# A change to a kernel

A Trainium2 kernel in Tile. Each change is traced through the code before it is run; then its result is given, and at the end why.

## The inputs

From the reference program:

~~~python
D_MODEL = 1024
BATCH = 1
SEQ = 512
DEPTH = 1
DEC_BATCH = 1
DEC_SEQ = 256
PAST_LEN = 128
DA_HEADS = 4
DA_HEAD_DIM = 64
DA_V_DIM = 2 * DA_HEAD_DIM
DA_WIDTH = DA_HEADS * DA_V_DIM
Q_BLOCK = 128
T5_BUCKETS = 32
T5_MAX_DIST = 128
GRID_W = 64
NA_HEADS = 8
NA_HEAD_DIM = 64
NA_WIDTH = NA_HEADS * NA_HEAD_DIM
NA_ROWS_MAX = 8
NA_COLS = 16
SPLIT_SIZES = (
    DA_HEADS * 2 * DA_HEAD_DIM,
    DA_HEADS * 2 * DA_HEAD_DIM,
    DA_WIDTH,
    DA_WIDTH,
    NA_WIDTH,
    NA_WIDTH,
    NA_WIDTH,
    NA_WIDTH,
    2 * D_MODEL,
)
IN_WIDTH = 4 * DA_WIDTH + 4 * NA_WIDTH + 2 * D_MODEL
NORM_EPS = 1e-6
SUBLN_EPS = 1e-5
kernel_name = "gated_diffattn_natten_encoder"
_drawn_inputs = setup_inputs
def setup_inputs(seed: int = 0) -> dict:
    key = jax.random.key(seed)
    ks = jax.random.split(key, 15)
    def nrm(k, shape, scale):
        return jax.random.normal(k, shape, jnp.float32) * scale
    return {
        "x_prompt": nrm(ks[0], (BATCH, SEQ, D_MODEL), 1.0),
        "x_sample": nrm(ks[1], (DEC_BATCH, DEC_SEQ, D_MODEL), 1.0),
        "t5_rel_bias": nrm(ks[2], (T5_BUCKETS, DA_HEADS), 0.5),
        "pre_norm_w": 1.0 + nrm(ks[3], (DEPTH, D_MODEL), 0.05),
        "post_norm_w": 1.0 + nrm(ks[4], (DEPTH, D_MODEL), 0.05),
        "w_in": nrm(ks[5], (DEPTH, D_MODEL, IN_WIDTH), D_MODEL ** -0.5),
        "lambda_q1": nrm(ks[6], (DEPTH, DA_HEAD_DIM), 0.1),
        "lambda_k1": nrm(ks[7], (DEPTH, DA_HEAD_DIM), 0.1),
        "lambda_q2": nrm(ks[8], (DEPTH, DA_HEAD_DIM), 0.1),
        "lambda_k2": nrm(ks[9], (DEPTH, DA_HEAD_DIM), 0.1),
        "subln_w": 1.0 + nrm(ks[10], (DEPTH, DA_V_DIM), 0.05),
        "na_rpb": nrm(ks[11], (DEPTH, NA_HEADS, 2 * NA_ROWS_MAX - 1, 2 * NA_COLS - 1), 0.5),
        "w_o_diff": nrm(ks[12], (DEPTH, DA_WIDTH, D_MODEL), DA_WIDTH ** -0.5),
        "w_o_na": nrm(ks[13], (DEPTH, NA_WIDTH, D_MODEL), NA_WIDTH ** -0.5),
        "w_out": nrm(ks[14], (DEPTH, D_MODEL, D_MODEL), D_MODEL ** -0.5),
    }
def setup_inputs(seed=0):
    import zlib
    import numpy as np
    out = dict(_drawn_inputs(seed))
    spreads = {}
    factors = {'lambda_q1': 3.009, 'lambda_k2': 8.0}
    for name, (base, spread) in spreads.items():
        noise = np.random.default_rng([zlib.crc32(name.encode()), seed]).standard_normal(out[name].shape)
        drawn = base * np.exp(spread * noise) if base else spread * noise
        out[name] = jnp.asarray(drawn.astype(out[name].dtype))
    for name, factor in factors.items():
        out[name] = (out[name] * factor).astype(out[name].dtype)
    return out
~~~

## The kernel

This version passes the check below.

~~~python
from contextlib import ExitStack
import numpy as np
import concourse.bass as bass
import concourse.tile as tile
from concourse import mybir
from concourse.bass_utils import run_bass_kernel_spmd
from concourse.masks import make_identity
F32 = mybir.dt.float32
F32R = mybir.dt.float32r
BF16 = mybir.dt.bfloat16
AF = mybir.ActivationFunctionType
ALU = mybir.AluOpType
P = 128
D = 1024
KT = 8
NP, NS = 512, 256
NT = NP + NS
TT = NT // P
HN = NT // 2
MASKED = -1.0e30
WARM = 9
LAT = dict(st=6.5, tv=2.0, vo=7.0, ss=2.0, s2=4.0, ks=9.0)
def _bucket(rel):
    n = abs(rel)
    b = n if n < 8 else 8 + sum(n >= s for s in (12, 16, 23, 32, 46, 64, 91))
    return b + (16 if rel > 0 else 0)
def _bias_tables(t5, rpb):
    def grid(shape):
        return [a.reshape(-1) for a in np.indices(shape)]
    a = []
    for rows, far in ((8, 48), (4, 32)):
        cq, rq = (x[:, None] for x in grid((P // rows, rows)))
        j, rk = grid((64 + far, rows))
        rel = (rk - rq) * 64 + j - far - cq
        a.append(np.moveaxis(t5[np.vectorize(_bucket)(rel)], -1, 0))
    b = np.full((8, P, 4, 256), MASKED, np.float32)
    def put(kind, own, dr, dc):
        for h in range(8):
            b[h, :, kind][own] = rpb[h][dr[own] + 7, dc[own] + 15]
    def wide(q, k):
        return np.broadcast_arrays(*[x[:, None] for x in q], *[x[None, :] for x in k])
    ci, rq, cj, rk = wide(grid((16, 8)), grid((32, 8)))
    put(0, (cj >= ci) & (cj < ci + 16), rk - rq, cj - ci - 8)
    e, ci, rq, f, cj, rk = wide(grid((2, 8, 8)), grid((2, 16, 8)))
    put(1, e == f, rk - rq, cj + 48 * f - ci - 56 * e)
    for t in range(2):
        ci, rq, cj, rk = wide(grid((32, 4)), grid((64, 4)))
        ci = ci + 32 * t
        start = np.clip(ci - 8, 0, 48)
        put(2 + t, (cj >= start) & (cj < start + 16), rk - rq, cj - ci)
    b = b.reshape(4, 2, P, 4, 256).transpose(0, 2, 3, 1, 4)
    return np.concatenate(a, axis=2), b.reshape(4, P, 2048)
def _ap(t, off, dims):
    return bass.AP(tensor=t.tensor, offset=t.offset + off, ap=[t.ap[0]] + dims)
def encoder(ctx, tc, xT, x_p, x_s, wv, wt, wo, wout, pre_w, post_w, subln, biasA, biasB,
            lams, y_p, y_s):
    nc = tc.nc
    def mm(*a, **k):
        return tc.keep_in_program_order(nc.tensor.matmul(*a, **k))
    def transpose(*a):
        return tc.keep_in_program_order(nc.tensor.transpose(*a))
    def pool(name, stack=ctx, side="left", **kw):
        return stack.enter_context(tc.tile_pool(name=name, side=side, **kw))
    const = pool("const", bufs=1)
    wpool = pool("wpool", bufs=3)
    hT_ctx = ctx.enter_context(ExitStack())
    hpool = pool("hpool", hT_ctx, bufs=1)
    vB_ctx = ctx.enter_context(ExitStack())
    vBpool = pool("vBpool", vB_ctx, bufs=1)
    vA_ctx = ctx.enter_context(ExitStack())
    vApool = pool("vApool", vA_ctx, bufs=1)
    dps = pool("dps", bufs=4, space=bass.MemoryType.PSUM)
    sps = pool("sps", bufs=2, space=bass.MemoryType.PSUM)
    tps = pool("tps", bufs=2, space=bass.MemoryType.PSUM)
    dpool = pool("dram", bufs=1, space=bass.MemoryType.DRAM)
    def dense_tile(nm):
        return dps.tile([P, 512], F32, tag="d", name=nm)
    def sc_tile(nm):
        return sps.tile([P, 512], F32, tag="s", name=nm)
    def tp_tile(nm):
        return tps.tile([P, 512], F32, tag="t", name=nm)
    prew = const.tile([P, KT], F32, name="prew")
    nc.sync.dma_start(prew, pre_w)
    st = ctx.enter_context(ExitStack())
    spool = pool("start", st, side="right", bufs=1)
    warm = spool.tile([P, 512], BF16, name="warm")
    nc.vector.memset(warm, 0.0)
    warm_ps = tp_tile("warm_ps")
    for _ in range(WARM):
        mm(warm_ps, warm[:, 0:P], warm, start=True, stop=True)
    warm_s = const.tile([P, 1], F32, name="warm_s")
    nc.scalar.copy(warm_s, warm[:, 0:1])
    ident = const.tile([P, P], F32, name="ident")
    make_identity(nc, ident)
    mhalf = const.tile([P, TT], F32, name="mhalf")
    nc.vector.memset(mhalf, -0.5)
    def load_raw(src, nm):
        raw = wpool.tile([P, 512], F32, tag="raw", bufs=6, name=nm)
        nc.sync.dma_start(raw, src)
        return raw
    def split(raw, nm, dst=None, bufs=3):
        hi = (dst or wpool).tile([P, 512], F32R, tag="hi", bufs=bufs, name=nm + "h")
        lo = (dst or wpool).tile([P, 512], F32R, tag="lo", bufs=bufs, name=nm + "l")
        split_to(hi, lo, raw)
        return hi, lo
    def load_w(src, nm, dst=None, bufs=3):
        return split(load_raw(src, nm), nm, dst, bufs)
    def split_to(hi, lo, src):
        nc.scalar.copy(hi, src)
        nc.vector.tensor_tensor(lo, src, hi.bitcast(F32), ALU.subtract)
    def tok_rows(xp, xs, j):
        if j < 4:
            return bass.AP(tensor=xp.tensor, offset=xp.offset + 16 * j * D,
                           ap=[[D, 16], [64 * D, 8], [1, D]])
        return bass.AP(tensor=xs.tensor, offset=xs.offset + 32 * (j - 4) * D,
                       ap=[[D, 32], [64 * D, 4], [1, D]])
    xk = [spool.tile([P, NT], F32, name=f"x{k}") for k in range(KT)]
    def sp_dma(*a):
        tc.keep_in_program_order(nc.sync.dma_start(*a))
    def start_loads(k):
        first = slice(0, NT if k else NT // 2)
        sp_dma(xk[k][:, first], xT[:, k, first])
        raws[k] = wpool.tile([P, 512], F32, tag="raw", bufs=6, name=f"wv{k}")
        if k < 2:
            nc.scalar.dma_start(raws[k], wv[k])
        else:
            sp_dma(raws[k], wv[k])
        if k == 0:
            sp_dma(xk[k][:, NT // 2:], xT[:, k, NT // 2:])
        if k >= 2:
            xn.append(spool.tile([P, D], F32, tag="xn", bufs=3, name=f"xn{k}"))
            sp_dma(xn[-1], tok_rows(x_p, x_s, k - 2))
    raws, xn = {}, []
    for k in range(4):
        start_loads(k)
    vA = [vApool.tile([P, 512], F32, name=f"vA{j}") for j in range(TT)]
    vB = [vBpool.tile([P, 512], F32, name=f"vB{j}") for j in range(TT)]
    ssq = spool.tile([P, TT], F32, name="ssq")
    rstd = const.tile([P, TT], F32, name="rstd")
    xp_hl = []
    def h_pair(tag, nm, n=NT):
        return (hpool.tile([P, n], F32R, tag="h" + tag, name="h" + nm),
                hpool.tile([P, n], F32R, tag="l" + tag, name="l" + nm))
    def xprep(k):
        hi, lo = h_pair(f"{k}", f"p{k}")
        xp_hl.append((hi, lo))
        n = NT if k else NT // 2
        for f in [slice(a, a + n) for a in range(0, NT, n)]:
            nc.scalar.activation(hi[:, f], xk[k][:, f], AF.Copy, scale=prew[:, k:k + 1])
            nc.vector.scalar_tensor_tensor(lo[:, f], xk[k][:, f], prew[:, k:k + 1],
                                           hi[:, f].bitcast(F32), ALU.mult, ALU.subtract)
    def v_psum(nm):
        return [dense_tile(f"{nm}d{i}") for i in range(4)] + [sc_tile(f"{nm}s{i}") for i in range(2)]
    def n_mms(out, xh, xl, whi, wlo, first, last, by_part=False):
        terms = ((xh, whi, first, False), (xh, wlo, False, False), (xl, whi, False, last))
        todo = [(j, o, t) for j, o in out for t in range(3)]
        for j, o, t in sorted(todo, key=lambda x: x[2]) if by_part else todo:
            x, w, a, z = terms[t]
            mm(o, x[:, j * P:(j + 1) * P], w, start=a, stop=z)
    def rstd_rows():
        ms = spool.tile([P, TT], F32, name="ms")
        nc.vector.tensor_scalar(ms, ssq, 1.0 / D, 1e-6, ALU.mult, ALU.add)
        nc.gpsimd.tensor_tensor(rstd, ms, mhalf, ALU.pow)
        ones = spool.tile([P, P], F32, name="ones")
        nc.vector.memset(ones, 1.0)
        diag = spool.tile([P, TT, P], F32, tag="ty", bufs=4, name="diag")
        rp = [tp_tile("rp0"), tp_tile("rp1")]
        for j in range(TT):
            nc.vector.tensor_scalar(diag[:, j], ident, rstd[:, j:j + 1], None, ALU.mult)
            mm(rp[j // 4][:, (j % 4) * P:(j % 4 + 1) * P], ones, diag[:, j],
               start=True, stop=True)
        nc.vector.tensor_copy(rb[:, 0:NP], rp[0])
        nc.vector.tensor_copy(rb[:, NP:NT], rp[1][:, 0:NS])
    va_ps = v_psum("va")
    rb = spool.tile([P, NT], F32, name="rb")
    for k in range(KT):
        xprep(k)
        w = split(raws[k], f"wv{k}")
        if k + 4 < KT:
            start_loads(k + 4)
        if k >= 2:
            nc.scalar.activation(xn[k - 2], xn[k - 2], AF.Square, accum_out=ssq[:, k - 2:k - 1])
        if k == 4:
            sub8 = const.tile([P, 1], F32, name="sub8")
            nc.sync.dma_start(sub8, subln)
            lv = spool.tile([P, 4, 64], F32, name="lv")
            nc.sync.dma_start(lv, bass.AP(tensor=lams.tensor, offset=lams.offset,
                                          ap=[[0, P], [64, 4], [1, 64]]))
        outs = list(enumerate(va_ps))
        for o in (outs[:3], outs[3:]) if k == KT - 1 else (outs,):
            n_mms(o, *xp_hl[k], *w, k == 0, k == KT - 1, k == 0)
            if len(o) == 3 and o[0][0] == 0:
                rstd_rows()
    def v_out(dst, ps):
        for j in range(TT):
            if j % 2:
                nc.vector.tensor_scalar(dst[j], ps[j], rstd[:, j:j + 1], None, ALU.mult)
            else:
                nc.scalar.activation(dst[j], ps[j], AF.Copy, scale=rstd[:, j:j + 1])
    v_out(vA, va_ps)
    X, Y, Z = [None] * KT, [None] * 4, [None] * 4
    N1, N2 = slice(0, HN), slice(HN, NT)
    def sub(eng, o, a, b):
        eng.tensor_tensor(o, a, b, ALU.subtract)
    tys = [None] * 4
    def new_split(d, i, nm, src):
        d[i] = h_pair(f"{nm}{i}", f"{nm}{i}_", src.shape[1])
        split_to(*d[i], src)
    def h_diffs(k):
        ha, hb = xk[k], xk[k + 4]
        ty = tys[k] = spool.tile([P, NT], F32, tag="ty", bufs=4, name=f"ty{k}")
        nc.vector.scalar_tensor_tensor(ha, ha, prew[:, k:k + 1], rb, ALU.mult, ALU.mult)
        sub(nc.vector, ty[:, N1], ha[:, N2], ha[:, N1])
        nc.vector.scalar_tensor_tensor(hb, hb, prew[:, k + 4:k + 5], rb, ALU.mult, ALU.mult)
        sub(nc.vector, ty[:, N2], hb[:, N2], ty[:, N1])
        new_split(Y, k, "y", ty)
    def h_first(k):
        X[k] = h_pair(f"{k}", f"{k}_")
        split_to(*[t[:, N1] for t in X[k]], xk[k][:, N1])
    def h_rest():
        for k in range(4):
            new_split(X, k + 4, "", xk[k + 4])
        for k in range(4):
            tz = spool.tile([P, HN], F32, tag="tz", bufs=2, name=f"tz{k}")
            sub(nc.vector, tz, xk[k + 4][:, N2], xk[k][:, N2])
            new_split(Z, k, "z", tz)
        for k in range(4):
            t4 = xk[k][:, N2]
            sub(nc.vector, t4, xk[k + 4][:, N1], tys[k][:, N2])
            split_to(*[t[:, N2] for t in X[k]], t4)
    nc.vector.tensor_scalar(sub8, sub8, 0.8, None, ALU.mult)
    vb_ps = v_psum("vb")
    for n, k in enumerate((0, 4, 1, 5, 2, 6, 3, 7)):
        w = load_w(wv[KT + k], f"wv{KT + k}")
        n_mms(list(enumerate(vb_ps)), *xp_hl[k], *w, n == 0, n == KT - 1)
        if k < 4:
            h_diffs(k)
        else:
            h_first(k - 4)
    v_out(vB, vb_ps)
    h_rest()
    def blocks(X, Y, Z):
        return {
            "B11": lambda k: [t[:, N1] for t in X[k]], "T4": lambda k: [t[:, N2] for t in X[k]],
            "B21": lambda k: [t[:, N1] for t in X[k + 4]],
            "B22": lambda k: [t[:, N2] for t in X[k + 4]],
            "T1": lambda k: [t[:, N1] for t in Y[k]], "T2": lambda k: [t[:, N2] for t in Y[k]],
            "T3": lambda k: Z[k],
        }
    hblk = blocks(X, Y, Z)
    lsum = const.tile([P, 2], F32, name="lsum")
    for i in range(2):
        nc.vector.tensor_tensor(lv[:, 2 * i], lv[:, 2 * i], lv[:, 2 * i + 1], ALU.mult)
        nc.vector.tensor_reduce(lsum[:, i:i + 1], lv[:, 2 * i], mybir.AxisListType.X, ALU.add)
    nc.scalar.activation(lsum, lsum, AF.Exp)
    nlam = const.tile([P, 1], F32, name="nlam")
    nc.vector.tensor_tensor(nlam, lsum[:, 1:2], lsum[:, 0:1], ALU.subtract)
    nc.vector.tensor_scalar(nlam, nlam, 0.2, None, ALU.subtract)
    st.close()
    com = ctx.enter_context(ExitStack())
    cpool = pool("cpool", com, side="right", bufs=2)
    stk = pool("stk", com, side="right", bufs=8)
    ppool = pool("ppool", com, side="right", bufs=5)
    ptpool = pool("ptpool", com, side="right", bufs=2)
    small = pool("small", com, side="right", bufs=4)
    tabpool = pool("tabpool", com, side="right", bufs=2)
    zd = [dpool.tile([P, NT], F32, name=f"zd{k}") for k in range(KT)]
    od = [dpool.tile([P, NT], F32, name=f"od{k}") for k in range(KT)]
    gd = [dpool.tile([P, NT], F32, name=f"gd{k}") for k in range(2 * KT)]
    rows_of = (slice(0, 64), slice(64, P))
    def stack_tiles(nm):
        return tuple(stk.tile([P, NT], F32R, tag="stk", name=nm + a) for a in "hl")
    def make_q(ts, src, n):
        hi, lo = ts[0][:, n], ts[1][:, n]
        nc.scalar.activation(hi, src, AF.Copy, scale=0.125)
        nc.vector.scalar_tensor_tensor(lo, src, 0.125, hi.bitcast(F32), ALU.mult, ALU.subtract)
    def make_k(ts, src, n):
        split_to(ts[0][:, n], ts[1][:, n], src)
    def score_mms(outs, q, k, qsl, ksl):
        for a, b, first, last in ((0, 0, True, False), (0, 1, False, False), (1, 0, False, True)):
            for m, o in enumerate(outs):
                mm(o, qsl(q[a][rows_of[m]]), ksl(k[b][rows_of[m]]), start=first, stop=last)
    def w_blocks(ia, ib, nm):
        a1, a2, b1, b2 = [load_raw(wt[n, :, s * 512:(s + 1) * 512], f"{nm}{n}{s}")
                          for n in (ia, ib) for s in range(2)]
        s1, s2, s4 = [wpool.tile([P, 512], F32, tag="sum", name=f"{nm}s{i}") for i in (1, 2, 4)]
        nc.gpsimd.tensor_tensor(s1, b1, b2, ALU.add)
        nc.gpsimd.tensor_tensor(s2, s1, a1, ALU.subtract)
        nc.gpsimd.tensor_tensor(b1, a1, b1, ALU.subtract)
        nc.gpsimd.tensor_tensor(s4, a2, s2, ALU.subtract)
        return {"A11": a1, "A12": a2, "A22": b2, "S1": s1, "S2": s2, "S3": b1, "S4": s4}
    def product(ps, w, h, first, nm):
        whi, wlo = split(w, nm)
        more = dict(skip_group_check=not first)
        for k in range(4):
            wh, wl = whi[:, k * P:(k + 1) * P], wlo[:, k * P:(k + 1) * P]
            rh, rl = hblk[h](k)
            mm(ps, wh, rh, start=first and k == 0, stop=False, **more)
            mm(ps, wh, rl, start=False, stop=False, **more)
            mm(ps, wl, rh, start=False, stop=k == 3, **more)
            yield 0.49
    held = []
    def pair(ia, ib, nm, use):
        w = w_blocks(ia, ib, nm)
        def bank(i):
            return dense_tile(f"{nm}x{i}")[:, 0:HN]
        def so_far(t, x):
            m = cpool.tile([P, HN], F32, tag=t, name=f"{nm}{t}")
            nc.scalar.copy(m, x)
            return m
        def add(o, x):
            nc.vector.tensor_tensor(o, o, x, ALU.add)
        x1 = bank(1)
        yield from product(x1, w["A11"], "B11", True, nm + "p1")
        m1 = so_far("m1", x1)
        if held:
            yield from held.pop()()
        x3 = bank(3)
        yield from product(x3, w["S1"], "T1", True, nm + "p5")
        m5 = so_far("m5", x3)
        yield from product(x1, w["S2"], "T2", False, nm + "p6")
        u2 = so_far("u2", x1)
        x2 = bank(2)
        yield from product(x2, w["A12"], "B21", True, nm + "p2")
        add(m1, x2)
        use(0, 0, m1)
        yield from product(x1, w["S3"], "T3", False, nm + "p7")
        add(m5, x1)
        use(1, 1, m5)
        yield from product(x3, w["S4"], "B22", False, nm + "p3")
        add(u2, x3)
        use(0, 1, u2)
        def tail():
            yield from product(x1, w["A22"], "T4", False, nm + "p4")
            yield from use(1, 0, x1) or ()
        held.append(tail)
    halves = (N1, N2)
    def qk_pair(kind, i, ia):
        nm = f"{kind}{i}"
        qs, ks = stack_tiles(f"q{nm}"), stack_tiles(f"k{nm}")
        def use(tile_, half, src):
            (make_k if tile_ else make_q)(ks if tile_ else qs, src, halves[half])
            if (tile_, half) == (1, 0):
                val[kind + "q", i], val[kind + "k", i] = qs, ks
                return [(kind + "k", i)]
        yield from pair(ia, ia + 1, nm, use)
    def spill_pair(ia, ib, da, db, nm):
        def use(tile_, half, src):
            if (tile_, half) == (1, 0):
                t = cpool.tile([P, HN], F32, tag="c21", bufs=1, name=f"{nm}c21")
                nc.scalar.copy(t, src)
                src = t
            nc.sync.dma_start((db if tile_ else da)[:, halves[half]], src)
        yield from pair(ia, ib, nm, use)
    def bias_table(kind, n):
        src = (biasA if kind == "A" else biasB)[n]
        t = tabpool.tile([P, 2048], F32, tag="tab", name=f"tab{kind}{n}")
        nc.sync.dma_start(t[:, 0:src.shape[1]], src)
        val["tab" + kind, n] = t
    def a_bias(h, gi, i):
        t = val["tabA", h]
        off, rows, far, cols = ((0, 8, 48, 16), (896, 4, 32, 32))[gi]
        a = off + (far - cols * i) * rows
        return t[:, a:a + 64 * rows].rearrange("p (c r) -> p c r", r=rows)
    def a_group(h, t0, nq, rows, gi):
        nk = nq * P
        x = {}
        key = ("A", h, t0)
        def banks(i):
            nm = f"{h}_{t0}_{i}"
            both = [sc_tile(f"sc{nm}{m}") for m in range(2)]
            for n in range(512 // nk):
                f = slice(n * nk, (n + 1) * nk)
                q0 = t0 + (i + n) * P
                x["sc", i + n] = [sc[:, f] for sc in both]
                score_mms(x["sc", i + n], val["Aq", h], val["Ak", h],
                          lambda t: t[:, q0:q0 + P], lambda t: t[:, t0:t0 + nk])
        def scores(i):
            if nk == 512 or i == 0:
                banks(i)
                for n in range(512 // nk):
                    soft(i + n)
                return (512 // nk) * 3.4 * nk / 2400
            return 0.0
        def soft(i):
            nm = f"{h}_{t0}_{i}"
            b = a_bias(h, gi, i)
            if i == 0:
                x["linv"] = small.tile([P, 4, 2], F32, tag="linv", name=f"linv{h}_{t0}")
                x["ss"] = small.tile([P, 4], F32, tag="ss", name=f"ss{h}_{t0}")
            linv = x["linv"]
            pm = []
            st_ = small.tile([P, 4], F32, tag="st", name=f"st{nm}")
            for m, sc in enumerate(x["sc", i]):
                p = ppool.tile([P, 512], F32, tag="p", name=f"p{nm}{m}")
                nc.vector.tensor_tensor_reduce(
                    out=p[:, 0:nk].rearrange("p (c r) -> p c r", r=rows),
                    in0=sc.rearrange("p (c r) -> p c r", r=rows), in1=b, scale=-1.0,
                    scalar=3.0e38, op0=ALU.add, op1=ALU.min, accum_out=st_[:, m:m + 1])
                nc.scalar.activation(p[:, 0:nk], p[:, 0:nk], AF.Exp, bias=st_[:, m:m + 1],
                                     scale=-1.0, accum_out=st_[:, 2 + m:3 + m])
                pm.append(p)
            nc.vector.reciprocal(linv[:, i], st_[:, 2:4])
            cf = small.tile([P, 1], F32, tag="cf", name=f"cf{nm}")
            nc.vector.tensor_scalar(cf, linv[:, i, 1:2], st_[:, 2:3], nlam, ALU.mult, ALU.mult)
            nc.vector.scalar_tensor_tensor(pm[0][:, 0:nk], pm[1][:, 0:nk], cf, pm[0][:, 0:nk],
                                           ALU.mult, ALU.add)
            x["p", i] = pm[0]
        def turn(i):
            nm = f"{h}_{t0}_{i}"
            pt = tp_tile(f"pt{nm}")
            for k in range(nq):
                transpose(pt[:, k * P:(k + 1) * P], x["p", i][:, k * P:(k + 1) * P], ident)
            pT = ptpool.tile([P, 512], F32, tag="pT", name=f"pT{nm}")
            nc.scalar.copy(pT[:, 0:nk], pt[:, 0:nk])
            x["t", i] = pT
            return nq * 0.109
        def pv(i):
            nm = f"{h}_{t0}_{i}"
            if i == 0:
                x["o"] = (tp_tile if t0 == 0 else sc_tile)(f"o{h}_{t0}")
            o = x["o"][:, i * P:(i + 1) * P]
            for k in range(nq):
                mm(o, x["t", i][:, k * P:(k + 1) * P], vA[t0 // P + k][:, h * P:(h + 1) * P],
                   start=k == 0, stop=k == nq - 1)
            jk = ppool.tile([P, P], F32, tag="jk", bufs=3, name=f"jk{nm}")
            nc.scalar.activation(jk, o, AF.Square, scale=x["linv"][:, i, 0:1],
                                 accum_out=x["ss"][:, i:i + 1])
            if i == nq - 1:
                norm()
            return nq * 0.218
        def norm():
            nm = f"{h}_{t0}"
            fr = small.tile([P, 4], F32, tag="fr", name=f"fr{nm}")
            nc.vector.tensor_scalar(fr[:, 0:nq], x["ss"][:, 0:nq], 1.0 / 128.0, 1e-5,
                                    ALU.mult, ALU.add)
            nc.gpsimd.tensor_tensor(fr[:, 0:nq], fr[:, 0:nq], mhalf[:, 0:nq], ALU.pow)
            nc.vector.tensor_tensor(fr[:, 0:nq], fr[:, 0:nq], x["linv"][:, 0:nq, 0], ALU.mult)
            on = ppool.tile([P, 512], F32, tag="p", name=f"on{nm}")
            for i in range(nq):
                nc.scalar.activation(on[:, i * P:(i + 1) * P], x["o"][:, i * P:(i + 1) * P],
                                     AF.Copy, scale=fr[:, i:i + 1])
            x["on"] = on
        def out():
            nm = f"{h}_{t0}"
            ot = tp_tile(f"ot{nm}")
            for i in range(nq):
                transpose(ot[:, i * P:(i + 1) * P], x["on"][:, i * P:(i + 1) * P], ident)
            uf = ppool.tile([P, 512], F32, tag="p", name=f"uf{nm}")
            nc.scalar.activation(uf[:, 0:nk], ot[:, 0:nk], AF.Copy, scale=sub8)
            nc.sync.dma_start(od[h][:, t0:t0 + nk], uf[:, 0:nk])
            return nq * 0.109
        s = {}
        for i in range(nq):
            deps = [(("Ak", h), LAT["ks"])] + ([(key + ("s", i - 1), LAT["ss"])] if i else [])
            s["s", i] = (key + ("s", i), deps, lambda i=i: scores(i))
            s["t", i] = (key + ("t", i), [(key + ("s", i), LAT["st"])], lambda i=i: turn(i))
            s["v", i] = (key + ("v", i), [(key + ("t", i), LAT["tv"])], lambda i=i: pv(i))
        s["o"] = (key + ("o",), [(key + ("v", nq - 1), LAT["vo"])], out)
        return s
    def a_head(h):
        p, q = a_group(h, 0, 4, 8, 0), a_group(h, NP, 2, 4, 1)
        order = [p["s", 0], p["s", 1], p["s", 2], p["t", 0], p["s", 3], p["v", 0], p["t", 1],
                 q["s", 0], p["v", 1], p["t", 2], q["s", 1], p["v", 2], p["t", 3], p["v", 3],
                 q["t", 0], q["v", 0], q["t", 1], q["v", 1]]
        return order, [p["o"], q["o"]]
    def b_pair(pr):
        x = {}
        key = ("B", pr)
        def shape(i):
            if i < 3:
                return (lambda t: t[:, 64 + i * P:64 + (i + 1) * P],
                        lambda t: t[:, i * P:(i + 2) * P],
                        lambda t: t[:, 64 + i * P:64 + (i + 1) * P], (i, i + 1), 0)
            if i == 3:
                return (lambda t: t, lambda t: _ap(t, 0, [[384, 2], [1, 128]]),
                        lambda t: _ap(t, 0, [[448, 2], [1, 64]]), (0, 3), 1)
            return (lambda t: t[:, NP + (i - 4) * P:NP + (i - 3) * P],
                    lambda t: t[:, NP:NT],
                    lambda t: t[:, (i - 4) * P:(i - 3) * P], (4, 5), i - 2)
        def scores(i):
            both = [sc_tile(f"bs{pr}_{i}{hh}") for hh in range(2)]
            for n in range(2):
                f = slice(n * 256, (n + 1) * 256)
                qs, ks = val["Bq", pr], val["Bk", pr]
                qsl, ksl, _, _, _ = shape(i + n)
                if i + n == 3:
                    qe = []
                    for a in range(2):
                        e = stk.tile([P, P], F32R, tag="qe", bufs=2, name=f"qe{pr}_{a}")
                        nc.vector.tensor_copy(e.rearrange("p (a c) -> p a c", a=2),
                                              _ap(qs[a].bitcast(F32), 0, [[448, 2], [1, 64]]))
                        qe.append(e)
                    qs = qe
                score_mms([sc[:, f] for sc in both], qs, ks, qsl, ksl)
            for n in range(2):
                soft(i + n, [sc[:, n * 256:(n + 1) * 256] for sc in both])
            return 0.82
        def soft(i, sc):
            nm = f"{pr}_{i}"
            bt = shape(i)[4]
            p = ppool.tile([P, 512], F32, tag="p", name=f"bp{nm}")
            st_ = small.tile([P, 4], F32, tag="st", name=f"bst{nm}")
            for hh in range(2):
                f = slice(hh * 256, (hh + 1) * 256)
                nc.vector.tensor_tensor_reduce(
                    out=p[:, f], in0=sc[hh], in1=val["tabB", pr][:, bt * 512 + hh * 256:bt * 512 + (hh + 1) * 256], scale=-1.0, scalar=3.0e38,
                    op0=ALU.add, op1=ALU.min, accum_out=st_[:, hh:hh + 1])
                nc.scalar.activation(p[:, f], p[:, f], AF.Exp, bias=st_[:, hh:hh + 1], scale=-1.0,
                                     accum_out=st_[:, 2 + hh:3 + hh])
            li = small.tile([P, 2], F32, tag="li", name=f"bli{nm}")
            nc.vector.reciprocal(li, st_[:, 2:4])
            for hh in range(2):
                f = slice(hh * 256, (hh + 1) * 256)
                nc.vector.tensor_scalar(p[:, f], p[:, f], li[:, hh:hh + 1], None, ALU.mult)
            x["p", i] = p
        def turn(i):
            nm = f"{pr}_{i}"
            pt = tp_tile(f"bpt{nm}")
            for k in range(4):
                transpose(pt[:, k * P:(k + 1) * P], x["p", i][:, k * P:(k + 1) * P], ident)
            pT = ptpool.tile([P, 512], F32, tag="pT", name=f"bpT{nm}")
            nc.scalar.copy(pT, pt)
            x["t", i] = pT
            return 0.44
        def pv(i):
            nm = f"{pr}_{i}"
            _, _, osl, vts, _ = shape(i)
            if i in (0, 4):
                x["o"] = tp_tile(f"ob{nm}")
            o_p, pT = x["o"], x["t", i]
            for hh in range(2):
                h = 2 * pr + hh
                for k in range(2):
                    mm(osl(o_p[hh * 64:(hh + 1) * 64]), vB[vts[k]][:, h * 64:(h + 1) * 64],
                       pT[:, (2 * hh + k) * P:(2 * hh + k + 1) * P], start=k == 0, stop=k == 1)
            if i in (3, 5):
                t0, n = (0, NP) if i == 3 else (NP, NS)
                uf = ppool.tile([P, 512], F32, tag="p", name=f"buf{nm}")
                nc.scalar.copy(uf[:, 0:n], o_p[:, 0:n])
                nc.sync.dma_start(od[4 + pr][:, t0:t0 + n], uf[:, 0:n])
            return 0.88
        s = {}
        for i in range(6):
            if i % 2 == 0:
                deps = [(("Bk", pr), LAT["ks"])] + ([(key + ("s", i - 2), LAT["s2"])] if i else [])
                s["s", i] = (key + ("s", i), deps, lambda i=i: scores(i))
            s["t", i] = (key + ("t", i), [(key + ("s", i & 6), LAT["st"] + 1.5 * (i & 1))],
                         lambda i=i: turn(i))
            s["v", i] = (key + ("v", i), [(key + ("t", i), LAT["tv"])], lambda i=i: pv(i))
        return [s[a, i] for a, i in (("s", 0), ("s", 2), ("t", 0), ("v", 0), ("t", 1), ("s", 4),
                                     ("v", 1), ("t", 2), ("v", 2), ("t", 3), ("v", 3), ("t", 4),
                                     ("v", 4), ("t", 5), ("v", 5))]
    val, ended = {}, {}
    def weave(dense, steps):
        now, dense_left = 0.0, True
        steps = list(steps)
        while steps or dense_left:
            if steps:
                name, deps, emit = steps[0]
                known = all(d in ended for d, _ in deps)
                ready = max([ended[d] + lat for d, lat in deps], default=0.0) if known else None
                if known and (ready <= now or not dense_left):
                    now = max(now, ready) + emit()
                    ended[name] = now
                    steps.pop(0)
                    continue
            try:
                got = next(dense)
                if isinstance(got, tuple):
                    ended[got] = now
                else:
                    now += got
            except StopIteration:
                dense_left = False
    def dense_work():
        fill = [(2 + 6 * i, 5 + 6 * i, zd[2 * i], zd[2 * i + 1], f"z{i}") for i in range(4)]
        gate = [(24 + 2 * c, 25 + 2 * c, gd[2 * c], gd[2 * c + 1], f"g{c}") for c in range(KT)]
        fill = [fill[0], gate[0], fill[1], gate[1], fill[2], gate[2], fill[3]] + gate[3:]
        per = (2, 1, 1, 1, 1, 1, 1, 1)
        for n in range(8):
            yield from qk_pair("AB"[n // 4], n % 4, 3 * n)
            for _ in range(per[n]):
                yield from spill_pair(*fill.pop(0))
        for f in fill:
            yield from spill_pair(*f)
        yield from held.pop()()
    def bias_step(kind, n):
        def emit():
            bias_table(kind, n)
            return 0.0
        return ((kind, "bias", n), [], emit)
    steps = [bias_step("A", 0)]
    late = []
    for h in range(4):
        ah, outs_ = a_head(h)
        ah.insert(1, bias_step("A", h + 1) if h < 3 else bias_step("B", 0))
        ah[1:1] = late
        late = outs_
        steps += ah
    for pr in range(4):
        bp = b_pair(pr)
        if pr < 3:
            bp.insert(2, bias_step("B", pr + 1))
        bp[2:2] = late
        late = []
        steps += bp
    weave(dense_work(), steps)
    vA_ctx.close()
    vB_ctx.close()
    com.close()
    p4 = ctx.enter_context(ExitStack())
    u = []
    for k in reversed(range(KT)):
        up = pool(f"u{k}", p4, side="right", bufs=1)
        u.insert(0, tuple(up.tile([P, NT], F32R, name=f"u{a}{k}") for a in "hl"))
        if k == 6:
            tzpool = pool("tzpool", p4, side="right", bufs=1)
    gpool = pool("gpool", p4, side="right", bufs=5)
    zpool = pool("zpool", p4, side="right", bufs=2)
    more = ExitStack()
    ztmp = pool("ztmp", more, side="right", bufs=2)
    gates = {}
    def load_gate(c, s):
        g = gpool.tile([P, NT], F32, tag="g", name=f"gt{c}{s}")
        nc.sync.dma_start(g, gd[2 * c + s])
        nc.scalar.activation(g, g, AF.Sigmoid)
        gates[c, s] = g
    cs = (0, 4, 1, 5, 2, 6, 3, 7)
    order = [(c, 0) for c in cs[:3]]
    for n, c in enumerate(cs):
        order += [(c, 1)] + ([(cs[n + 3], 0)] if n + 3 < KT else [])
    for k in range(KT):
        zp = (zpool, ztmp)[k % 2]
        zt = zp.tile([P, NT], F32, tag="zt", name=f"zt{k}")
        ot = zp.tile([P, NT], F32, tag="ot", name=f"ot{k}")
        nc.sync.dma_start(zt, zd[k])
        nc.sync.dma_start(ot, od[k])
        nc.scalar.activation(zt, zt, AF.Silu)
        nc.vector.tensor_tensor(zt, zt, ot, ALU.mult)
        split_to(*u[k], zt)
    for c, s in order[:3]:
        load_gate(c, s)
    more.close()
    hT_ctx.close()
    mpool = pool("mpool", bufs=1)
    xpool = pool("xpool", bufs=1)
    MX, MY, MZ = [None] * KT, [None] * 4, [None] * 4
    part = {}
    def m_pair(nm, n=NT):
        return (mpool.tile([P, n], F32R, name="mh" + nm), mpool.tile([P, n], F32R, name="ml" + nm))
    def m_split(pr, f, src):
        split_to(pr[0][:, f], pr[1][:, f], src)
    def merge_blocks(c, m):
        k = c % 4
        eng = nc.vector if k == 3 else nc.gpsimd
        if c < 4:
            MX[k], MY[k] = m_pair(f"x{k}"), m_pair(f"y{k}")
            ty = zpool.tile([P, NT], F32, tag="ot", name=f"mty{k}")
            m_split(MX[k], N1, m[:, N1])
            sub(eng, ty[:, N1], m[:, N2], m[:, N1])
            m_split(MY[k], N1, ty[:, N1])
            part[k] = m, ty
            return
        ha, ty = part[k]
        MX[c], MZ[k] = m_pair(f"x{c}"), m_pair(f"z{k}", HN)
        sub(eng, ty[:, N2], m[:, N2], ty[:, N1])
        m_split(MY[k], N2, ty[:, N2])
        tz = tzpool.tile([P, HN], F32, tag="tz", bufs=1, name=f"mtz{k}")
        m_split(MX[c], slice(0, NT), m)
        sub(eng, tz, m[:, N2], ha[:, N2])
        sub(eng, ha[:, N2], m[:, N1], ty[:, N2])
        m_split(MZ[k], slice(0, HN), tz)
        m_split(MX[k], N2, ha[:, N2])
    def rb_tile(src, nm, where):
        t = where.tile([P, 512], F32, tag="rb", bufs=4, name=nm)
        nc.sync.dma_start(t, src)
        return t
    def x_right(k, where):
        return [rb_tile(wout[q + k, 1], f"wx{k}{q}", where) for q in (0, 4)]
    def x_sum(k):
        S.append(xpool.tile([P, 512], F32, tag="sum", bufs=4, name=f"xs{k}"))
        nc.gpsimd.tensor_tensor(S[k], *x_right(k, xpool), ALU.add)
    A11, A12, A21, A22, S = [], [], [], [], []
    late = []
    for c, s in order:
        if (c, s) not in gates:
            load_gate(c, s)
        g = gates[c, s]
        whi, wlo = load_w(wo[c, :, s * 512:(s + 1) * 512], f"wo{c}{s}")
        bank = (dense_tile, sc_tile, dense_tile)[order.index((c, s)) % 3]
        ps = [bank(f"y{c}{s}{i}")[:, 0:HN] for i in range(2)]
        for k in range(4):
            wh, wl = whi[:, k * P:(k + 1) * P], wlo[:, k * P:(k + 1) * P]
            uh, ul = u[4 * s + k]
            for w_, r_, a, z in ((wh, uh, k == 0, False), (wh, ul, False, False),
                                 (wl, uh, False, k == 3)):
                for i in range(2):
                    mm(ps[i], w_, r_[:, halves[i]], start=a, stop=z)
        n = order.index((c, s))
        if 6 <= n < 10:
            x_sum(n - 6)
        if n in (11, 12):
            for t, a in zip(x_right(n - 11, xpool), (A21, A22)):
                a.append(t)
        for i in range(2):
            nc.vector.tensor_tensor(g[:, halves[i]], g[:, halves[i]], ps[i], ALU.mult)
        if late:
            merge_blocks(*late.pop())
        if s:
            mf = zpool.tile([P, NT], F32, tag="zt", name=f"mf{c}")
            nc.vector.tensor_tensor(mf, gates[c, 0], gates[c, 1], ALU.add)
            late.append((c, mf))
        if (c, s) == (cs[-2], 1):
            merge_blocks(*late.pop())
            A11 += [load_raw(wout[k, 0], f"wx{k}a") for k in range(4)]
    mblk = blocks(MX, MY, MZ)
    xr = [None] * TT
    def x_mms(x, blk, k, i, w, first, f=slice(0, 512)):
        sh, sl = [a[:, i * P:(i + 1) * P] for a in mblk[blk](k)]
        more = dict(skip_group_check=not first)
        mm(x[:, f], sh, w[0][:, f], start=first and k == 0, stop=False, **more)
        mm(x[:, f], sh, w[1][:, f], start=False, stop=False, **more)
        mm(x[:, f], sl, w[0][:, f], start=False, stop=k == 3, **more)
    def x_product(xs, w, nm, blk, first):
        for k in range(4):
            wk = split(w[k], f"{nm}{k}")
            for i in range(3):
                x_mms(xs[i], blk, k, i, wk, first)
    def pin(x, on=True):
        return tc.keep_in_program_order(x) if on else x
    def root(j):
        r = rs[:, j:j + 1]
        pin(nc.vector.tensor_reduce(r, sq[:, j], mybir.AxisListType.X, ALU.add))
        pin(nc.gpsimd.tensor_tensor(r, r, mhalf[:, 0:1], ALU.pow))
    def finish(j):
        rows = tok_rows(y_p, y_s, j)
        for s, y in enumerate(yt[j]):
            pin(nc.vector.scalar_tensor_tensor(y, y, rs[:, j:j + 1], xr[j][:, s * 512:s * 512 + 512],
                                               ALU.mult, ALU.add))
            (nc.scalar if s and j == 2 else nc.sync).dma_start(
                bass.AP(tensor=rows.tensor, offset=rows.offset + s * 512,
                        ap=list(rows.ap[:2]) + [[1, 512]]), y)
    def add(o, x, pinned=False):
        pin(nc.vector.tensor_tensor(o, o, x, ALU.add), pinned)
    def use(b, t, i, src, eng=None, pinned=False, f=slice(0, 512), part=0):
        j = i + 3 * t
        jk = fpool.tile([P, 512], F32, tag="jk", bufs=2, name=f"jk{b}{j}{part}")
        pin(nc.scalar.activation(jk[:, f], src, AF.Square, scale=1.0 / 32.0,
                                 accum_out=sq[:, j, b + part:b + part + 1]), pinned)
        pin((eng or nc.vector).tensor_tensor(yt[j][b][:, f], src,
                                             postb[:, b * 512 + f.start:b * 512 + f.stop],
                                             ALU.mult), pinned)
    x1 = [tp_tile("o1t0"), tp_tile("o1t1"), sc_tile("o1s")]
    x3 = [sc_tile("o3s"), dense_tile("o3d0"), dense_tile("o3d1")]
    x_product(x1, A11, "x1", "B11", True)
    merge_blocks(*late.pop())
    p4.close()
    fpool = pool("fpool", side="right", bufs=1)
    kpool = pool("kpool", side="right", bufs=1)
    xrpool = pool("xrpool", side="right", bufs=1)
    for k in (2, 3):
        for t, a in zip(x_right(k, fpool), (A21, A22)):
            a.append(t)
    A12 += [load_raw(wout[4 + k, 0], f"wx{k}c") for k in range(4)]
    postb = kpool.tile([P, D], F32, name="postb")
    nc.sync.dma_start(postb, bass.AP(tensor=post_w.tensor, offset=post_w.offset,
                                     ap=[[0, P], [1, D]]))
    sq = kpool.tile([P, TT, 4], F32, name="sq")
    nc.vector.memset(sq, 0.0)
    nc.vector.memset(sq[:, :, 3:4], 1e-6)
    rs = kpool.tile([P, TT], F32, name="rs")
    m1, m5, u2, y4 = [[kpool.tile([P, 512], F32, name=f"{nm}_{i}") for i in range(3)]
                      for nm in ("m1", "m5", "u2", "y4")]
    yt = [(m1[j], y4[j]) if j < 3 else (u2[j - 3], m5[j - 3]) for j in range(TT)]
    def so_far(m, xs):
        for i in range(3):
            nc.scalar.copy(m[i], xs[i])
    so_far(m1, x1)
    x_product(x3, S, "x5", "T1", True)
    so_far(m5, x3)
    for k in range(4):
        nc.gpsimd.tensor_tensor(S[k], S[k], A11[k], ALU.subtract)
    x_product(x1, S, "x6", "T2", False)
    so_far(u2, x1)
    for k in range(4):
        nc.gpsimd.tensor_tensor(S[k], A12[k], S[k], ALU.subtract)
    x_product(x3, S, "x3", "B22", False)
    for k in range(4):
        nc.gpsimd.tensor_tensor(A21[k], A11[k], A21[k], ALU.subtract)
    for i in range(3):
        add(u2[i], x3[i])
        use(0, 1, i, u2[i])
    x2 = [dense_tile(f"o2d{i}") for i in range(3)]
    x_product(x2, A12, "x2", "B21", True)
    for j in (3, 4, 5, 0, 1, 2):
        xr[j] = xrpool.tile([P, D], F32, tag="xr", bufs=6, name=f"xr{j}")
        nc.sync.dma_start(xr[j], tok_rows(x_p, x_s, j))
    for i in range(3):
        add(m1[i], x2[i])
        use(0, 0, i, m1[i])
    def split_in(k, src, nm, *where):
        t = [w[0].tile([P, 512], F32R, tag=w[1], bufs=w[2], name=f"{nm}{k}{a}")
             for w, a in zip(where, "hl")]
        split_to(*t, src[k])
        return t
    raw = wpool, "raw", 6
    w7 = [split_in(k, A21, "x7", raw, raw) if k < 3 else split(A21[k], f"x7{k}") for k in range(4)]
    w4 = [split_in(k, A22, "x4", (kpool, "x4h", 4), (xpool, "sum", 4)) for k in range(4)]
    for i in range(3):
        for k in range(4):
            x_mms(x1[i], "T3", k, i, w7[k], False)
        add(m5[i], x1[i], True)
        use(1, 1, i, m5[i], pinned=True)
        root(3 + i)
        if i:
            finish(2 + i)
    for i in range(3):
        fs = (slice(0, 256), slice(256, 512)) if i == 2 else (slice(0, 512),)
        for f in fs:
            for k in range(4):
                x_mms(x1[i], "T4", k, i, w4[k], False, f)
        for n, f in enumerate(fs):
            use(1, 0, i, x1[i][:, f], None, True, f, n)
        root(i)
        if i < 2:
            finish((5, 0)[i])
        else:
            finish(1)
            finish(2)
def _layout(i):
    x_p = np.ascontiguousarray(i["x_prompt"][0])
    x_s = np.ascontiguousarray(i["x_sample"][0])
    xp = x_p.reshape(8, 64, D).transpose(1, 0, 2).reshape(NP, D)
    xs = x_s.reshape(4, 64, D).transpose(1, 0, 2).reshape(NS, D)
    xT = np.concatenate([xp, xs]).T.reshape(KT, P, NT).transpose(1, 0, 2)
    w = i["w_in"][0]
    def cols(a, n):
        return w[:, a:a + n].reshape(KT, P, n).transpose(1, 0, 2)
    def rows(m):
        return m.reshape(KT, P, 512)
    order = []
    for h in range(4):
        order += [h * P, 512 + h * P, 1536 + h * P]
    for h in range(4):
        order += [2048 + h * P, 2560 + h * P, 3584 + h * P]
    for c in range(8):
        order += [4096 + c * P, 5120 + c * P]
    wt = np.stack([cols(a, P).reshape(P, 1024) for a in order])
    wv = np.concatenate([rows(w[:, a:a + 512]) for a in (1024, 3072)])
    wo = np.concatenate([i["w_o_diff"][0], i["w_o_na"][0]])
    wo = wo.reshape(KT, P, KT, P).transpose(2, 1, 0, 3).reshape(KT, P, 1024)
    wx = i["w_out"][0]
    wout = wx.reshape(KT, P, 2, 512).transpose(0, 2, 1, 3)
    bias_a, bias_b = _bias_tables(i["t5_rel_bias"], i["na_rpb"][0])
    lams = np.stack([i[n][0] for n in ("lambda_q1", "lambda_k1", "lambda_q2", "lambda_k2")])
    return {
        "xT": xT, "x_p": x_p, "x_s": x_s, "wv": wv, "wt": wt, "wo": wo, "wout": wout,
        "pre_w": i["pre_norm_w"][0].reshape(KT, P).T, "post_w": i["post_norm_w"][0],
        "subln": i["subln_w"][0].reshape(P, 1), "biasA": bias_a, "biasB": bias_b, "lams": lams,
    }
def kernel(**inputs):
    import concourse.bacc as bacc
    arrays = {k: np.ascontiguousarray(v) for k, v in
              _layout({k: np.asarray(v) for k, v in inputs.items()}).items()}
    nc = bacc.Bacc("TRN2", target_bir_lowering=False, num_devices=1)
    args = [nc.dram_tensor(n, a.shape, mybir.dt.from_np(a.dtype), kind="ExternalInput").ap()
            for n, a in arrays.items()]
    outs = [nc.dram_tensor(n, s, F32, kind="ExternalOutput").ap()
            for n, s in (("y_p", (NP, D)), ("y_s", (NS, D)))]
    with tile.TileContext(nc) as tc, ExitStack() as ctx:
        encoder(ctx, tc, *args, *outs)
    r = run_bass_kernel_spmd(nc, [arrays], core_ids=[0])
    res = r.results[0]
    return res["y_p"].reshape(1, NP, D), res["y_s"].reshape(1, NS, D)
~~~

## The check

Each version is built for the chip and then run in the instruction-level simulator with its race detector on. The run must end, and the outputs must be finite and agree with the reference within bounds. A version can fail by a data race, a semaphore race, a deadlock, NaN or inf, wrong values, a read of memory that it has not written, or a refusal by the build. The simulator fills memory that was never written with NaN and refuses most reads of bytes that still belong to an earlier tile. Tile gives a tile its slot at its first write; tiles of one tag take their slots in the order in which the code first writes them, while other ready work may be reordered; a deadlock over slots is found when the kernel is built.

## Change 1, to the kernel above

~~~diff
--- before.py
+++ after.py
@@ -217,13 +217,15 @@
     def h_first(k):
         X[k] = h_pair(f"{k}", f"{k}_")
         split_to(*[t[:, N1] for t in X[k]], xk[k][:, N1])
-    def h_rest():
+    def h_lower():
         for k in range(4):
             new_split(X, k + 4, "", xk[k + 4])
+    def h_across():
         for k in range(4):
             tz = spool.tile([P, HN], F32, tag="tz", bufs=2, name=f"tz{k}")
             sub(nc.vector, tz, xk[k + 4][:, N2], xk[k][:, N2])
             new_split(Z, k, "z", tz)
+    def h_last():
         for k in range(4):
             t4 = xk[k][:, N2]
             sub(nc.vector, t4, xk[k + 4][:, N1], tys[k][:, N2])
@@ -238,7 +240,6 @@
         else:
             h_first(k - 4)
     v_out(vB, vb_ps)
-    h_rest()
     def blocks(X, Y, Z):
         return {
             "B11": lambda k: [t[:, N1] for t in X[k]], "T4": lambda k: [t[:, N2] for t in X[k]],
@@ -256,14 +257,6 @@
     nlam = const.tile([P, 1], F32, name="nlam")
     nc.vector.tensor_tensor(nlam, lsum[:, 1:2], lsum[:, 0:1], ALU.subtract)
     nc.vector.tensor_scalar(nlam, nlam, 0.2, None, ALU.subtract)
-    st.close()
-    com = ctx.enter_context(ExitStack())
-    cpool = pool("cpool", com, side="right", bufs=2)
-    stk = pool("stk", com, side="right", bufs=8)
-    ppool = pool("ppool", com, side="right", bufs=5)
-    ptpool = pool("ptpool", com, side="right", bufs=2)
-    small = pool("small", com, side="right", bufs=4)
-    tabpool = pool("tabpool", com, side="right", bufs=2)
     zd = [dpool.tile([P, NT], F32, name=f"zd{k}") for k in range(KT)]
     od = [dpool.tile([P, NT], F32, name=f"od{k}") for k in range(KT)]
     gd = [dpool.tile([P, NT], F32, name=f"gd{k}") for k in range(2 * KT)]
@@ -337,8 +330,11 @@
     halves = (N1, N2)
     def qk_pair(kind, i, ia):
         nm = f"{kind}{i}"
-        qs, ks = stack_tiles(f"q{nm}"), stack_tiles(f"k{nm}")
+        made = []
         def use(tile_, half, src):
+            if not made:
+                made.extend(stack_tiles(f"{a}{nm}") for a in "qk")
+            qs, ks = made
             (make_k if tile_ else make_q)(ks if tile_ else qs, src, halves[half])
             if (tile_, half) == (1, 0):
                 val[kind + "q", i], val[kind + "k", i] = qs, ks
@@ -605,7 +601,21 @@
         bp[2:2] = late
         late = []
         steps += bp
-    weave(dense_work(), steps)
+    dense = dense_work()
+    for _ in range(4):
+        next(dense)
+    h_lower()
+    h_across()
+    h_last()
+    st.close()
+    com = ctx.enter_context(ExitStack())
+    cpool = pool("cpool", com, side="right", bufs=2)
+    stk = pool("stk", com, side="right", bufs=8)
+    ppool = pool("ppool", com, side="right", bufs=5)
+    ptpool = pool("ptpool", com, side="right", bufs=2)
+    small = pool("small", com, side="right", bufs=4)
+    tabpool = pool("tabpool", com, side="right", bufs=2)
+    weave(dense, steps)
     vA_ctx.close()
     vB_ctx.close()
     com.close()
@@ -780,14 +790,14 @@
     x_product(x3, S, "x5", "T1", True)
     so_far(m5, x3)
     for k in range(4):
-        nc.gpsimd.tensor_tensor(S[k], S[k], A11[k], ALU.subtract)
+        pin(nc.gpsimd.tensor_tensor(S[k], S[k], A11[k], ALU.subtract))
+    for k in range(4):
+        pin(nc.gpsimd.tensor_tensor(A21[k], A11[k], A21[k], ALU.subtract))
     x_product(x1, S, "x6", "T2", False)
     so_far(u2, x1)
     for k in range(4):
-        nc.gpsimd.tensor_tensor(S[k], A12[k], S[k], ALU.subtract)
+        pin(nc.gpsimd.tensor_tensor(S[k], A12[k], S[k], ALU.subtract))
     x_product(x3, S, "x3", "B22", False)
-    for k in range(4):
-        nc.gpsimd.tensor_tensor(A21[k], A11[k], A21[k], ALU.subtract)
     for i in range(3):
         add(u2[i], x3[i])
         use(0, 1, i, u2[i])
~~~

### Trace

1. The hunks, in order.
 - `h_rest` is cut into `h_lower` (X[4..7]), `h_across` (Z, tag "tz") and `h_last` (N2 half of X[0..3]); bodies are unchanged.
 - The call `h_rest()` after `v_out(vB, vb_ps)` is removed.
 - `st.close()` and the six right-side pools (`cpool`, `stk`, `ppool`, `ptpool`, `small`, `tabpool`) leave their place.
 - `qk_pair` creates its stack tiles at the first `use`, through the list `made`.
 - Before `weave`: four `next(dense)`, then the three h functions, `st.close()`, the pools, and `weave(dense, steps)`.
 - At the end: `S[k] - A11[k]`, `A11[k] - A21[k]` and `A12[k] - S[k]` are pinned on GpSimd, and the A21 subtraction moves ahead of the "x6" product.

2. What do four `next(dense)` run? `dense_work` enters `qk_pair("A", 0, 0)`, then `pair(0, 1, "A0", use)`. The first trip runs `w_blocks` (four loads of tag "raw", three "sum" tiles, four GpSimd operations), `x1 = bank(1)`, the split of A11, and the k=0 matmuls, then `yield 0.49`. Trips two and three emit k=1 and k=2. Trip four emits k=3 with `stop=k == 3` and stops at the yield. The fifth resumption, inside `weave`, runs `m1 = so_far("m1", x1)`. So `cpool` is not touched early, and as a closure name of `encoder` it is bound before trip five. `held` is tested only after that.

3. Does p1 read bytes of X not yet written? It uses "B11": `[t[:, N1] for t in X[k]]` for k=0..3. `h_first(k - 4)` ran for k=4,5,6,7 in the vb loop, setting X[0..3] and writing `t[:, N1]` of both halves. The lambdas index the list at call time. The N2 halves, X[4..7] and Z are read only by T4, B21, B22 and T3, all after trip five. T1 and T2 read Y, written by `h_diffs` in the vb loop. Every read has an earlier writer.

4. Do the delayed h functions collide with p1 or with older tiles? `h_lower` writes tags "h4".."h7" and "l4".."l7", whose earlier tiles `xp_hl[4..7]` are last read by the vb matmuls, already written in the code. For X[0..3], `h_last` writes N2 (columns 384..767) while p1 reads N1 (0..383): disjoint. The order inside is kept: `tz` reads `xk[k][:, N2]` before `h_last` overwrites it, and `xk[k + 4]` is not changed between. `tys[k][:, N2]` is still in its slot: tag "ty" has four slots, and after `diag` four `ty` tiles follow, with no fifth later. Values stay as before.

5. Could closing `st` late leave an overlap or a stack-order fault? On the right side only "start" is open until `st.close()`; `dpool` tiles and `nlam` lie elsewhere. Nothing placed by trips one to four is on the right: raw, hi, lo and sum are in `wpool` on the left, x1 in `dps`. The com pools open after the close, so their tiles reuse start bytes only after the recorded accesses end. `lv` is read before the close. Space while "start" is open: left about 30 KiB wpool, 84 hpool, 24 vA and vB, plus constants; right about 57 for "start". The sum is near 196 KiB of about 208, and neither pool gained a tag. "sum" belongs to `wpool`, which lies beneath `hpool` and so had its extent during "start" already.

6. Can p1 and the h functions wait on each other? The h functions need the vb matmuls and vector work; p1 needs X N1 and wpool slots. "raw" holds six, and the last wv tiles free after their splits. "hi" and "lo" rotate by three and free on matmuls already ordered. x1 takes a "d" bank after `v_out(vB)` has read it; `v_out` does not depend on p1. The later `so_far` waits for the start pool to be released, which depends only on earlier instructions. No cycle.

7. Lazy stack tiles: does the tag order change? Slots go by first write. q is first written in `use(0, 0, m1)`, k in `use(1, 1, m5)`, the same order. `made` is fresh per `qk_pair` call, extended once with `(qh, ql)` and `(kh, kl)`. The deferred tail calls the same closure, so `use(1, 0, x1)` finds them and stores them in `val`. All six halves' writers match the old names.

8. Weave timing: the four yields are not added to `now`. The first step, the bias load, has no dependencies and runs at 0. Later readiness is measured from `ended` entries, so all shift by 1.96 alike and the emission sequence after p1 is the old one. The "tab" tile is written by that first step, before scores.

9. The moved A21 subtraction: are the data ready and unclobbered? A21[0..1] load at n=11,12 and A21[2..3] from `fpool`, both before this point. A11 is only read. S came from its own `x_right` loads, so no other reader needs the old A21; its readers are the `w7` splits, later. Operands are float32 SBUF tiles on GpSimd, no PSUM. The Trainium skill's GPSIMD page says consecutive Pool instructions are no barrier across cores, but these are same-partition elementwise operations, with Tile tracking the dependencies.

10. Can the pins deadlock? "raw" has six slots: A11 takes four and A12[0], A12[1] two, so A12[2] needs A11[0] freed, and A12[3] needs A11[1]. Pinned order is S−A11 for k=0..3, then A11−A21 for k=0..3, then A12−S. By the time A12[2]−S[2] is reached, all A11 reads on GpSimd are behind it, and the A11 splits for "x1" precede them. A21[2], A21[3] wait for `fpool`, hence at most for p4's release: `u`, gates and merge operations, all earlier in the code, with those GpSimd operations unpinned and not held behind these. Matmul order also agrees: S−A11 follows "x5" splits and precedes "x6"; A12−S follows "x6" splits and precedes "x3". The later pinned `root` powers come after. With the old order the pin would have closed a cycle at A12[2]; the move is what opens it.

11. `pin` is defined before these loops, and `on=True` by default. The values entering x6 (S4-type sums), x3 and T3 are as before.

12. Forecast: no fault found. The riskiest access is the load of A12[2] into a "raw" slot under pinned GpSimd order; the moved line `pin(nc.gpsimd.tensor_tensor(A21[k], A11[k], A21[k], ALU.subtract))` ahead of A12−S closes it. The early p1 read of X is closed by `h_first`. The version is expected to pass.

Verdict before the run: it passes the check (chance of passing: 90 in 100).

### Result

The version passed the check. It also gave the right result on a Trainium2 chip.

## Why change 1 passed

A near version deadlocked:

~~~text
DeadlockException: Deadlock detected!
Tile wx2c_6320 (needed by I-6321, InstDMACopy from kernel.py::99) is waiting for a slot of tag 'raw' of pool 'wpool' (bufs=6); all of that tag's slots are held by wx0a_6167, wx0c_6316, wx1a_6169, wx1c_6318, wx2a_6171, wx3a_6173.
Tile x42l_6635 (needed by I-6637, InstTensorTensor from kernel.py::110) is waiting for a slot of tag 'sum' of pool 'xpool' (bufs=4); all of that tag's slots are held by x40l_6627, x41l_6631, xs2_5853, xs3_5906.
If the tiles on a line above must be live at the same time, raise bufs= for their tag or give some of them another tag.
  line 881, in kernel: with tile.TileContext(nc) as tc, ExitStack() as ctx:
~~~

From that version to this one:

~~~diff
--- before.py
+++ after.py
@@ -792,4 +792,6 @@
     for k in range(4):
         pin(nc.gpsimd.tensor_tensor(S[k], S[k], A11[k], ALU.subtract))
+    for k in range(4):
+        pin(nc.gpsimd.tensor_tensor(A21[k], A11[k], A21[k], ALU.subtract))
     x_product(x1, S, "x6", "T2", False)
     so_far(u2, x1)
@@ -797,6 +799,4 @@
         pin(nc.gpsimd.tensor_tensor(S[k], A12[k], S[k], ALU.subtract))
     x_product(x3, S, "x3", "B22", False)
-    for k in range(4):
-        pin(nc.gpsimd.tensor_tensor(A21[k], A11[k], A21[k], ALU.subtract))
     for i in range(3):
         add(u2[i], x3[i])
~~~

The weak spot is tag "raw" of `wpool`, six slots. `A11` takes four tiles and `A12` loads the first two of its four into the rest. The third, `wx2c`, needs an `A11` slot back. `A11[0]` is released only after its last reader, `nc.gpsimd.tensor_tensor(A21[k], A11[k], A21[k], ALU.subtract)`.

In the near version that subtraction was pinned behind `pin(nc.gpsimd.tensor_tensor(S[k], A12[k], S[k], ALU.subtract))`. At k=2 the pinned GpSimd order waits for `wx2c`, `wx2c` waits for `A11[0]`, and the release stands later in the same pinned order. The message shows this: `wx2c_6320` waits on "raw", held by `wx0a`, `wx1a`, `wx2a`, `wx3a`, `wx0c` and `wx1c`. Its second line follows from the first: `x42l_6635` waits on "sum", where `xs2` and `xs3` still await `A12[k] - S[k]` for k=2 and k=3, and the "x3" splits that read it.

This version pins the `A21` subtractions before the "x6" product, so all `A11` reads precede `A12[2] - S[2]`. The kernel before the change had the bad code order, but those operations were not pinned, so the scheduler could move them. The rule, slots against a pinned order, comes from the code and the message.

The trace in hindsight. Step 10 decided it, naming "raw", `A12[2]` and the cycle that the old order would close; the near run confirms it.

Step 7 is false in "All six halves' writers": `use` is called for (0,0), (1,1), (0,1) and (1,0), which is four.

Step 11 is false in "x6 (S4-type sums)": "x6" takes S minus `A11`, the S2 form; `A12` minus that, the S4 form, feeds "x3".

The pass settles the early first product, the late `st.close()` and the lazily made stack tiles.

To carry over. When operations on one engine are pinned in code order, check for each pooled tile they wait on whether the slot it needs is released by an operation pinned later in that same order.
